# A change to a kernel

A Trainium2 kernel in Tile. Each change is traced through the code before it is run; then its result is given, and at the end why.

## The inputs

From the reference program:

~~~python
D_MODEL = 1024
BATCH = 1
SEQ = 256
DEPTH = 2
GRID_W = 64
CTX_LEN = 256
HEAD_DIM = 64
ROPE_THETA = 10000.0
EPS = 1e-6
N_SUB = 3
N_MOD = 3 * N_SUB
D_FF = 2816
S5_WIDTH = D_MODEL // 2
S5_GROUP = 16
S5_GROUPS = S5_WIDTH // S5_GROUP
S5_STATE = 64
S5_MIN_STEP = 1e-3
S5_MAX_STEP = 1e-1
GA_HEADS = (D_MODEL // 2) // HEAD_DIM
GA_KV = GA_HEADS // 4
AB_IN = S5_WIDTH + (GA_HEADS + 2 * GA_KV) * HEAD_DIM
Q_BLOCK = 128
WIN_HEADS = D_MODEL // HEAD_DIM
WIN_KV = WIN_HEADS // 4
WINDOW = 128
WIN_BLOCK = 128
WIN_IN = (WIN_HEADS + 2 * WIN_KV) * HEAD_DIM
N_EVEN = (DEPTH + 1) // 2
N_ODD = DEPTH // 2
kernel_name = 'hybrid_s5_gqa_swa_macaron_dit'
_drawn_inputs = setup_inputs
def setup_inputs(seed: int = 0) -> dict:
    key = jax.random.key(seed)
    ks = iter(jax.random.split(key, 32))
    f32 = jnp.float32
    def nrm(shape, scale):
        return scale * jax.random.normal(next(ks), shape, f32)
    d = D_MODEL
    g, p, hh = S5_GROUPS, S5_STATE, S5_GROUP
    return {
        'x': nrm((BATCH, SEQ, d), 1.0),
        'c': nrm((BATCH, d), 1.0),
        'ctx': nrm((BATCH, CTX_LEN, d), 1.0),
        'c_ctx': nrm((d,), 1.0),
        'mod_w': nrm((DEPTH, d, N_MOD * d), 0.5 * d ** -0.5),
        'mod_b': nrm((DEPTH, N_MOD * d), 0.01),
        'norm_g': 1.0 + nrm((DEPTH, N_SUB, d), 0.02),
        'ffn_wg': nrm((DEPTH, 2, d, D_FF), d ** -0.5),
        'ffn_wu': nrm((DEPTH, 2, d, D_FF), d ** -0.5),
        'ffn_wd': nrm((DEPTH, 2, D_FF, d), D_FF ** -0.5),
        'w_out': nrm((DEPTH, d, d), d ** -0.5),
        'qk_norm': 1.0 + nrm((DEPTH, 2, HEAD_DIM), 0.02),
        'ab_w_in': nrm((N_EVEN, d, AB_IN), d ** -0.5),
        's5_lam_re': -0.5 + nrm((N_EVEN, 2, g, p), 0.01),
        's5_lam_im': jnp.pi * jnp.arange(p, dtype=f32) + nrm((N_EVEN, 2, g, p), 0.01),
        's5_b_re': nrm((N_EVEN, 2, g, p, hh), (2 * hh) ** -0.5),
        's5_b_im': nrm((N_EVEN, 2, g, p, hh), (2 * hh) ** -0.5),
        's5_c_re': nrm((N_EVEN, 2, g, hh, p), p ** -0.5),
        's5_c_im': nrm((N_EVEN, 2, g, hh, p), p ** -0.5),
        's5_log_step': jax.random.uniform(next(ks), (N_EVEN, 2, g), f32,
                                          math.log(S5_MIN_STEP), math.log(S5_MAX_STEP)),
        's5_d': nrm((N_EVEN, S5_WIDTH), 1.0),
        's5_glu_w': nrm((N_EVEN, 2, S5_WIDTH, S5_WIDTH), S5_WIDTH ** -0.5),
        'win_w_in': nrm((N_ODD, d, WIN_IN), d ** -0.5),
        'win_sink': nrm((N_ODD, WIN_HEADS), 0.5),
    }
def setup_inputs(seed=0):
    import zlib
    import numpy as np
    out = dict(_drawn_inputs(seed))
    spreads = {}
    factors = {'mod_b': 5.682,
     'norm_g': 8.0,
     'qk_norm': 8.0,
     's5_lam_re': 64.0,
     's5_lam_im': 37.736,
     's5_b_re': 51.808,
     's5_b_im': 53.976,
     's5_c_re': 53.112,
     's5_c_im': 55.536,
     's5_log_step': 42.336,
     'win_sink': 8.0}
    for name, (base, spread) in spreads.items():
        noise = np.random.default_rng([zlib.crc32(name.encode()), seed]).standard_normal(out[name].shape)
        drawn = base * np.exp(spread * noise) if base else spread * noise
        out[name] = jnp.asarray(drawn.astype(out[name].dtype))
    for name, factor in factors.items():
        out[name] = (out[name] * factor).astype(out[name].dtype)
    return out
~~~

## The kernel

This version passes the check below. Parts that the changes do not touch are left out, as marked.

~~~python
import math
from contextlib import ExitStack
import numpy as np
import concourse.bass as bass
import concourse.tile as tile
from concourse import mybir
from concourse._compat import with_exitstack
from concourse.masks import make_identity
F32 = mybir.dt.float32
F32R = mybir.dt.float32r
BF16 = mybir.dt.bfloat16
AF = mybir.ActivationFunctionType
OP = mybir.AluOpType
AX = mybir.AxisListType
PSUM = bass.MemoryType.PSUM
DRAM = bass.MemoryType.DRAM
D = 1024
KT = D // 128
NTOK = 512
DFF = 2816
HD = 64
EPS = 1e-6
CTX, LAT = 0, 1
SPAN = [slice(0, 256), slice(256, 512)]
NEG = -1e30
def raw_ap(t, offset, pattern):
    return bass.AP(tensor=t.tensor, offset=t.offset + offset, ap=[list(p) for p in pattern])
@with_exitstack
def hybrid_kernel(ctx: ExitStack, tc: tile.TileContext, x, c, ctx_in, c_ctx, mod_w, mod_b, norm_g, ffn_wg, ffn_wu,
                  ffn_wd, w_out, qk_norm, ab_w_in, lam_re, lam_im, b_re, b_im, c_re, c_im, log_step, s5_d, glu_w,
                  win_w_in, win_sink, rope, out, dbg=None):
    nc = tc.nc
    V, S, G, T = nc.vector, nc.scalar, nc.gpsimd, nc.tensor
    dbg = dbg or {}
    def pool(name, bufs=1, **kw):
        return ctx.enter_context(tc.tile_pool(name=name, bufs=bufs, **kw))
    S5_TICKS = (0, 3, 7, 9, 12, 15, 17, 19)
    S5_LAG = (0, 3, 4, 6)
    QL = (1, 2, 2, 2)
    FK = (0, 1, 3, 6)
    MK = (0, 1, 5, 6)
    WK = (0, 1, 4, 6)
    QE = (1, 1, 1, 1)
    LOG = (6,)
    LOG = [(("wkv", 1), ("wq", 0, 0), ("wq", 0, 1), ("wq", 1, 0), ("wq", 1, 1), ("wo1", 0), ("wo1", 1))[i] for i in LOG]
    DM = (5,)
    MB = 1
    AE = (1, 1)
    TN = 1
    TG = 0
    ML = 1
    CN = 1
    PA = (1,)
    WU = 0
    MX = ()
    DP = (0, 0)
    TLS = (3, 3)
    SF = (1, 1)
    SO = 1
    MA = 2
    MW = 2
    AB1 = 6
    WA = 2
    IL = 0
    NW = (1, 2)
    LD = 3
    KC = 0
    QC = (0, 1, 0, 0)
    WX = 1
    WS = 2
    PG = 1
    ST = (1, 1)
    WK0 = 7
    RM = {(0,2):1,(1,0):1,(2,0):1,(2,2):1,(3,2):1,(4,0):1}
    FL = (1, 3)
    SPL = (1, 1, 1, 1)
    LT = 0
    GT = 3
    GN = 1
    AH = 26
    KL = ((3, 7), (1, 2), (2, 3), (1, 1))
    PB = (8, 6)
    TBB = 3
    SB = 1
    ctx.enter_context(tc.manual_schedule())
    const = pool("const")
    resid = pool("resid")
    hpool = pool("hpool")
    ring = pool("ring")
    tmp = pool("tmp")
    psum = pool("psum", space=PSUM)
    dram = pool("dram", space=DRAM)
    def ps(name, tag="mm", shape=(128, 512)):
        return psum.tile(list(shape), F32, name=name, tag=tag, bufs={"mm": 4, "tp": 2, "ms": 2}[tag])
    def tt(name, shape, tag=None, bufs=2, dtype=F32):
        return tmp.tile(list(shape), dtype, name=name, tag=tag or name, bufs=bufs)
    ident = const.tile([128, 128], F32, name="ident")
    make_identity(nc, ident)
    ones = const.tile([128, 1], F32, name="ones")
    V.memset(ones, 1.0)
    mhalf = const.tile([128, 1], F32, name="mhalf")
    V.memset(mhalf, -0.5)
    small = {}
    def small_loads():
        rowsA = tt("rowsA", [64, 128], tag="half", bufs=3)
        nc.sync.dma_start(rowsA[0:8], c_ctx.rearrange("(a b) -> a b", b=128))
        nc.scalar.dma_start(rowsA[8:16], c.rearrange("o (a b) -> (o a) b", b=128))
        nc.gpsimd.dma_start(rowsA[16:64], norm_g.rearrange("l s (a b) -> (l s a) b", b=128))
        small["rowsA"] = rowsA
        for l in range(2):
            rowsB = tt("rowsB", [72, 128], tag="hh2", bufs=3)
            nc.scalar.dma_start(rowsB, mod_b[l].rearrange("(a b) -> a b", b=128))
            small["rowsB", l] = rowsB
    colsA = const.tile([128, 64], F32, name="colsA")
    normg = colsA[:, 16:64].rearrange("p (l s k) -> p l s k", l=2, s=3)
    silc = const.tile([128, KT, 32], F32, name="silc")
    V.memset(silc, 0.0)
    one2 = const.tile([128, 2, 32], F32, name="one2")
# ... lines 119 to 121 left out
    modb = const.tile([128, 2, 9, KT], F32, name="modb")
    sel = const.tile([128, 2], F32, name="sel")
# ... lines 124 to 126 left out
    def small_cols():
        pA = ps("pA", "tp")
        T.transpose(pA[:, 0:64], small["rowsA"], ident[0:64, 0:64])
        V.tensor_copy(colsA, pA[:, 0:64])
        S.activation(silc[:, :, 0:2], colsA[:, 0:16].rearrange("p (s k) -> p k s", s=2), AF.Silu)
        for l in range(2):
            pB = ps("pB", "tp")
            T.transpose(pB[:, 0:72], small["rowsB", l], ident[0:72, 0:72])
            V.tensor_copy(modb[:, l], pB[:, 0:72].rearrange("p (j k) -> p j k", j=9))
    m = const.tile([128, 2, 9, KT, 2], F32, name="m")
    xT = resid.tile([128, KT, NTOK], F32, name="xT")
    class Operand:
        def __init__(self, name):
            self.name, self.t = name, [None, None]
            for half in range(2):
                self.renew(half)
        def renew(self, half, dtype=F32R):
            n = "%s%d" % (self.name, half)
            self.t[half] = hpool.tile([128, 2, 4, 256], dtype, name=n, tag=n)
            return self.t[half]
        def __getitem__(self, ix):
            return self.t[ix[2] // 4][ix[:2] + (ix[2] % 4,) + ix[3:]]
    hh, hl = Operand("hh"), Operand("hl")
    def both(p):
        return p.rearrange("p (a b) -> p a b", a=2)
    def tokens(t):
        return t // 2, slice((t % 2) * 128, (t % 2 + 1) * 128)
    bg = []
    lo_q = []
    def tick(hold=False):
        for _ in range(1):
            if not hold:
                flush()
            for _ in range(lo_rate[0]):
                if lo_q:
                    lo_q.pop(0)[1]()
            for g in list(bg):
                if next(g, "end") == "end":
                    bg.remove(g)
    lo_rate = [2]
    calm, calm_n = [], [CN]
    def calm_tick():
        tick()
        for _ in range(calm_n[0]):
            if calm and next(calm[0], "end") == "end":
                calm.pop(0)
    def drain(g):
        n = 0
        for _ in g:
            n += 1
        if g in bg:
            bg.remove(g)
    def split(dst_hi, dst_lo, src, eng=None):
        (S.copy if eng is None else eng.tensor_copy)(dst_hi, src)
        V.tensor_sub(dst_lo, src, dst_hi.bitcast(F32))
    RB = 3
# ... lines 183 to 185 left out
    def fetch():
        while st["fetched"] < len(plan) and st["fetched"] < st["released"] + RB:
            i = st["fetched"]
            kind, key, a, b, srcs = plan[i]
            raw = ring.tile([128, 2048], F32, name="raw", tag="raw", bufs=RB)
            rv = raw[:, 0:a * b].rearrange("p (a b) -> p a b", a=a)
            for dst, src in srcs(rv):
                nc.sync.dma_start(dst, src)
            raws[i] = rv
            st["fetched"] += 1
    def prep(upto):
        while st["prepped"] <= upto and st["prepped"] < st["fetched"]:
            i = st["prepped"]
            kind, key, a, b, srcs = plan[i]
            if kind != "w":
                st["prepped"] += 1
                continue
            hi = ring.tile([128, 2048], F32R, name="whi", tag="whi", bufs=2)
            lo = ring.tile([128, 2048], F32R, name="wlo", tag="wlo", bufs=2)
# ... lines 205 to 208 left out
            for j in range(np_):
                js = slice(j * a // np_, (j + 1) * a // np_)
                S.copy(v[0][:, js], raw[:, js])
                lo_q.append((i, lambda eng=G if key in LOG else V, js=js, v=v, raw=raw, a=a: lo_part(js, v, raw, a, eng)))
            prepped[i] = v
            st["prepped"] += 1
    def lo_part(js, v, raw, a, eng):
        eng.tensor_sub(v[1][:, js], raw[:, js], v[0][:, js].bitcast(F32))
        if js.stop == a:
            st["released"] += 1
            fetch()
    def lo_done(i):
        while lo_q and lo_q[0][0] <= i:
            lo_q.pop(0)[1]()
    def run_mods(n=None):
        while st["cur"] < len(plan) and plan[st["cur"]][0] == "m" and n != 0:
            n = None if n is None else n - 1
            i = st["cur"]
            fetch()
            mod_chunk(plan[i][1], raws.pop(i))
            st["cur"] += 1
            st["released"] += 1
            fetch()
    def ahead():
        i = st["cur"]
        while i < len(plan) and plan[i][0] != "w":
            i += 1
        prep(i)
    def use_raw(key):
        fetch()
        i = next(i for i in raws if plan[i][1] == key)
        return raws.pop(i)
    def done_raw():
        st["released"] += 1
        fetch()
    def use(key, pre=True, mods=True):
        if mods:
            run_mods()
        while plan[st["cur"]][0] == "s":
            st["cur"] += 1
        i = st["cur"]
        assert plan[i][1] == key, (plan[i][1], key)
        fetch()
        prep(i)
        lo_done(i)
        st["cur"] += 1
        if pre:
            ahead()
        return prepped.pop(i)
    def w_spec(key, w, r0, nr, c0, ncol):
        plan.append(("w", key, nr, ncol, lambda rv: [
            (rv, w[r0:r0 + nr * 128, c0:c0 + ncol].rearrange("(k p) n -> p k n", p=128))]))
    def m_spec(l, j, ch):
        plan.append(("m", (l, j, ch), 2, 1024, lambda rv: [
            (rv, mod_w[l, ch * 256:(ch + 1) * 256, j * D:(j + 1) * D].rearrange("(k p) n -> p k n", p=128))]))
    def m0_spec(j, cb):
        plan.append(("m", (0, j, -1 - cb), 8, 256, lambda rv: [
            (rv, mod_w[0, :, j * D + cb * 256:j * D + (cb + 1) * 256].rearrange("(k p) n -> p k n", p=128))]))
    def spread(specs, mods):
        ml = [(l, j, ch) for l, j in mods for ch in range(4)]
        n = len(specs)
        done = 0
        for i, sp in enumerate(specs):
            w_spec(*sp)
            want = max(min(i + 1, 4), (len(ml) * (i + 1) + n - 1) // n)
            while done < min(want, len(ml)):
                m_spec(*ml[done])
                done += 1
    FG = ((0, 6), (6, 6), (12, 6), (18, 4))
# ... lines 278 to 291 left out
    def mm3(o, lhs, rhs, start, stop):
        T.matmul(o, lhs[0], rhs[0], start=start, stop=False)
        T.matmul(o, lhs[0], rhs[1], start=False, stop=False)
        T.matmul(o, lhs[1], rhs[0], start=False, stop=stop)
    mod_ps, mod_done = {}, set()
    def mod_finish(l, j, kt, pm, tag="sm"):
        sm = tt("sm", [128, 256], tag=tag, bufs=1 if tag == "sm" else 3)
        V.tensor_copy(sm, pm[:, 0:256])
        pending.append(lambda: mod_finish2(l, j, kt, sm, pm))
    pending = []
    def flush():
        while pending:
            pending.pop(0)()
    def mod_finish2(l, j, kt, sm, pm):
# ... lines 306 to 324 left out
        for k in range(k0, k1):
            mod_done.add((l, j, k))
    def mod_chunk(key, raw):
        l, j, ch = key
        if ch == 0:
            flush()
        if ch < 0:
            cb = -1 - ch
            pm = ps("pm", "mm" if j == 7 else "ms")
            for kk in range(2):
                for g in range(4):
                    T.matmul(pm[32 * g:32 * g + 32, 0:256], silc[:, g * 2 + kk, :], raw[:, g * 2 + kk, :],
                             start=kk == 0, stop=kk == 1, tile_position=(0, 32 * g))
            mod_finish(l, j, (2 * cb, 2 * cb + 2), pm, "hh2" if j else "sm")
            return
        if ch == 0:
            mod_ps[l, j] = ps("pm", "ms")
        pm = mod_ps[l, j]
        for kk in range(2):
            k = ch * 2 + kk
            for g in range(4):
                T.matmul(pm[32 * g:32 * g + 32, 0:256], silc[:, k, :], raw[:, kk, g * 256:(g + 1) * 256],
                         start=k == 0, stop=k == KT - 1, tile_position=(0, 32 * g))
        if ch == 3:
            mod_finish(l, j, (0, KT), pm)
# ... lines 350 to 352 left out
        raw, ma = {}, {}
        def load(i):
            if i < len(items):
                j, c0, k = items[i]
                raw[i] = alloc("mraw", i)
                nc.sync.dma_start(raw[i], mod_w[l, k * 128:(k + 1) * 128, j * D + c0 * width:j * D + (c0 + 1) * width])
# ... lines 359 to 382 left out
    def mod_alloc(hid):
        return lambda name, i: hid.tile([128, 1024], F32, name=name, tag=name, bufs={"mraw": 3, "ma": 2}[name])
    acc, sq_late = {}, {}
    def sq_part(d, s_):
        if s_ in sq_late:
            G.tensor_add(acc[s_], acc[s_], sq_late.pop(s_))
        if d == 0:
            acc[s_] = tt("acc%d" % s_, [128, 256], bufs=1)
            S.activation(acc[s_], xT[:, d, SPAN[s_]], AF.Square)
            return
        sq = tt("sq", [128, 256], tag="half", bufs=3)
        S.activation(sq, xT[:, d, SPAN[s_]], AF.Square)
        sq_late[s_] = sq
    def norm_gen(l, s, s_, wait=NW, lag=1):
        for _ in range(wait[0]):
# ... lines 398 to 412 left out
        for _ in range(wait[1]):
# ... lines 414 to 437 left out
        def __init__(self, l, s, streams=(CTX, LAT), wait=NW, lag=1):
            self.k = {s_: -1 for s_ in streams}
            self.g = {s_: self.run(l, s, s_, (wait[0] + (len(streams) == 2 and wait[0] > 0 and s_ == LAT), wait[1]), lag)
                      for s_ in streams}
        def run(self, l, s, s_, wait, lag):
            for k in norm_gen(l, s, s_, wait, lag):
                if k is not None:
                    self.k[s_] = k
                yield
        def start(self, s_):
            bg.append(self.g[s_])
        def need(self, s_, k):
            while self.k[s_] < k:
                next(self.g[s_])
            if k == KT - 1 and self.g[s_] in bg:
                bg.remove(self.g[s_])
        def need_both(self, k):
            for s_ in (CTX, LAT):
                next(self.g[s_])
            for s_ in (CTX, LAT):
                self.need(s_, k)
    def residual(d, psrc, l, j, s_):
        if (l, j, d) not in mod_done:
            flush()
        assert (l, j, d) in mod_done
        sl = SPAN[s_]
        V.scalar_tensor_tensor(xT[:, d, sl], psrc, m[:, l, j, d, s_:s_ + 1], xT[:, d, sl], op0=OP.mult, op1=OP.add)
    def hidden_post(hid, pg, pu, w):
        sg = tt("sg", [128, 512], tag="full", bufs=3)[:, 0:w]
        S.activation(sg, pg, AF.Silu)
        def rest(pu=pu):
            hm = tt("hm", [128, 512], tag="h", bufs=2)[:, 0:w]
            V.tensor_mul(hm, sg, pu)
            a = hid.tile([128, w], F32R, name="ahi", tag="ahi", bufs=7)
            b = hid.tile([128, w], F32R, name="alo", tag="alo", bufs=7)
            split(a, b, hm)
            return a, b
        return rest
# ... lines 476 to 557 left out
                    def part(e, f):
                        es = slice(e * 128, (e + 1) * 128)
                        mm3(pds[e], (cd[0][:, f, es], cd[1][:, f, es]), hidden[f], f == 0, f == n - 1)
# ... lines 561 to 582 left out
                def part(s_, d, fs):
                    cd = cds[d // 4]
                    es = slice((d % 4) * 128, (d % 4 + 1) * 128)
                    if (s_, d) not in pds:
                        pds[s_, d] = ps("pd")
                    for f in fs:
                        mm3(pds[s_, d][:, 0:256], (cd[0][:, f, es], cd[1][:, f, es]),
                            (hidden[f][0][:, SPAN[s_]], hidden[f][1][:, SPAN[s_]]), f == 0, f == n - 1)
# ... lines 591 to 603 left out
    def ffn_last(l, i, nm, hid, gB, xo):
        NP = DFF // 256
# ... lines 606 to 659 left out
    gains = const.tile([128, 2, 2, 64], F32, name="gains")
    rp = const.tile([128, 2, 64], F32, name="rp")
    ropeC = const.tile([128, 2, 2, 64], F32, name="ropeC")
    ropeS = const.tile([128, 2, 2, 64], F32, name="ropeS")
    def attn_loads():
        nc.gpsimd.dma_start(gains, raw_ap(qk_norm, 0, [[0, 128], [1, 256]]).rearrange("p (l z d) -> p l z d", l=2, z=2))
        nc.gpsimd.dma_start(sinkb[:, 0], raw_ap(win_sink, 0, [[0, 128], [1, 16]]))
        nc.gpsimd.dma_start(rp, rope.rearrange("(t p) z -> p t z", p=128))
    def rope_tables(l):
        for z in range(2):
            for hf in range(2):
                hs = slice(hf * 32, hf * 32 + 32)
                ho = slice(32 - hf * 32, 64 - hf * 32)
                G.tensor_mul(ropeC[:, z, :, hs], rp[:, :, 0:32], gains[:, l, z, None, hs].to_broadcast([128, 2, 32]))
                G.tensor_mul(ropeS[:, z, :, hs], rp[:, :, 32:64], gains[:, l, z, None, ho].to_broadcast([128, 2, 32]))
            G.tensor_scalar(ropeS[:, z, :, 0:32], ropeS[:, z, :, 0:32], -1.0, None, op0=OP.mult)
    masks = const.tile([128, 3, 128], BF16, name="masks")
    sinkb = const.tile([128, 2, 16], F32, name="sinkb")
    def win_masks():
        mf = tt("mf", [128, 2, 128], tag="half", bufs=3)
        G.memset(mf, 0.0)
        G.affine_select(mf[:, 0], mf[:, 0], pattern=[[-1, 128]], base=0, channel_multiplier=1,
                        compare_op=OP.is_ge, fill=NEG)
        G.affine_select(mf[:, 1], mf[:, 1], pattern=[[1, 128]], base=0, channel_multiplier=-1,
                        compare_op=OP.is_ge, fill=NEG)
        G.tensor_copy(masks[:, 0:2], mf)
        G.tensor_copy(masks[:, 2], ident)
        G.tensor_scalar(sinkb[:, 1], sinkb[:, 0], -1.0, None, op0=OP.mult)
    scr = const.tile([128, 1], F32, name="scr")
    def warm(f):
        S.activation(scr, ones, f)
# ... lines 691 to 710 left out
    def q_gen(ap, psrc, l, t, qT, h0, tok, rq, lag=1, eng=V, wait=1, ce=V):
        y, ss = rope_from(psrc, 8, l, 0, t, eng)
        for _ in range(wait):
# ... lines 714 to 718 left out
        for i0 in (0, 4):
            hl = ap.tile([128, 4, 2, 64], F32R, name="qhl", tag="qhl", bufs=2 if l == 0 else 4)
            split(hl[:, :, 0], hl[:, :, 1], y[:, i0:i0 + 4], ce)
            hls.append(hl)
        for _ in range(lag):
# ... lines 724 to 731 left out
    def k_gen(ap, psrc, nh, l, t, kTh, kTl, tok, lag=(1, 1)):
        y, ss = rope_from(psrc, nh, l, 1, t)
        G.tensor_scalar(ss, ss, 1.0 / HD, EPS, op0=OP.mult, op1=OP.add)
        r = tt("hr", [128, nh])
        G.tensor_tensor(r, ss, mhalf.to_broadcast([128, nh]), op=OP.pow)
        for _ in range(lag[0]):
            yield
        V.tensor_mul(y, y, r[:, :, None].to_broadcast([128, nh, 64]))
        hls = []
        for i0 in range(0, nh, 2):
            hl = ap.tile([128, 2, 4, 64], F32R, name="khl", tag="P", bufs=PB[l])
            yy = y[:, i0:i0 + 2, None, :].to_broadcast([128, 2, 2, 64])
            (S.copy if KC & 1 + l else V.tensor_copy)(hl[:, :, 0:2], yy)
            V.tensor_sub(hl[:, :, 2:4], yy, hl[:, :, 0:2].bitcast(F32))
            hls.append(hl)
        for _ in range(lag[1]):
            yield
        for i0 in range(0, nh, 2):
            pt = ps("pkt", "tp")
            for i in range(2):
                for z in range(2):
                    T.transpose(pt[:, (z * 2 + i) * 128:(z * 2 + i + 1) * 128],
                                hls[i0 // 2][:, i, 2 * z:2 * z + 2].rearrange("p a d -> p (a d)").bitcast(F32), ident)
            S.copy(kTh[:, i0:i0 + 2, tok], pt[:, 0:256].rearrange("p (h q) -> p h q", h=2))
            S.copy(kTl[:, i0:i0 + 2, tok], pt[:, 256:512].rearrange("p (h q) -> p h q", h=2))
        ready.add(("k", l, tok.start))
    def attention(ap, units, qT, rq, kTh, kTl, v, dst, pt_slots, mask=None, sinkb=None, pbufs=4):
# ... lines 759 to 780 left out
        def softmax(u, kvl, prev):
            if (u, kvl) in state:
# ... lines 783 to 792 left out
                P = []
                for i in range(2):
                    p = ap.tile([128, 512], F32, name="P", tag="P", bufs=pbufs)
# ... lines 796 to 813 left out
        def transposes(u, kvl):
            P, sm = state[u, kvl]
            nkb = units[u][3]
            pts = pt_slots[pt_n[0] % len(pt_slots)]
            pt_n[0] += 1
            for i in range(2):
                pt = ps("ppt", "tp")
                for kb in range(nkb):
                    T.transpose(pt[:, kb * 128:(kb + 1) * 128], P[i][:, kb * 128:(kb + 1) * 128], ident)
                S.copy(pts[:, 0:nkb, i * 128:(i + 1) * 128], pt[:, 0:nkb * 128].rearrange("p (b q) -> p b q", b=nkb))
            state[u, kvl] = pts
        def values(u):
            qcol, kvp, hg0, nkb, msk = units[u]
            po = ps("po", "ms")
            for kb in range(nkb):
                for kvl in range(2):
                    kv = kvp * 2 + kvl
                    T.matmul(po[kvl * 64:kvl * 64 + 64, 0:256], v[:, kb, kv * 64:kv * 64 + 64], state[u, kvl][:, kb, :],
                             start=kb == 0, stop=kb == nkb - 1, tile_position=(0, kvl * 64))
            for i in range(2):
                hi, lo = dst(u, i)
                V.tensor_copy(hi, po[:, i * 128:(i + 1) * 128])
                V.tensor_sub(lo, po[:, i * 128:(i + 1) * 128], hi.bitcast(F32))
# ... lines 837 to 853 left out
    at_d = dram.tile([4, 128, 2, 1024], F32, name="at_d")
    me_d = dram.tile([4, 128, 2, 2, 2, 3, 128], F32, name="me_d")
    tab_d = dram.tile([2, 128, 2, 1024], F32, name="tab_d")
    tp_d = dram.tile([240, 512], F32, name="tp_d")
    u_d = dram.tile([512, 512], F32, name="u_d")
    def me_ap(blk, z):
        return me_d[blk // 2][:, blk % 2].rearrange("p e b z n -> p (e b) z n")[:, :, z, :]
    rho8 = const.tile([128, 32], F32, name="rho8")
    def s5_prep(pp):
        def pt_(name, shape, tag=None, bufs=1):
            return pp.tile(list(shape), F32, name=name, tag=tag or name, bufs=bufs)
        E = G
        def cmul(orr, oi, ar, ai, br, bi, t, e=None, t2=None, e2=None):
            e = e or E
            t2, e2 = t if t2 is None else t2, e2 or e
            e.tensor_mul(orr, ar, br)
            e.tensor_mul(t, ai, bi)
            e.tensor_sub(orr, orr, t)
            e2.tensor_mul(oi, ar, bi)
            e2.tensor_mul(t2, ai, br)
            e2.tensor_add(oi, oi, t2)
        dma = nc.sync.dma_start
        late = []
        def out_dma(dst, src):
            late.append((dst, src))
        def flush_dma():
            while late:
                dma(*late.pop(0))
# ... lines 882 to 891 left out
        for _ in range(6):
# ... lines 893 to 911 left out
        W = [128, 96]
# ... lines 913 to 928 left out
        for _ in range(3):
# ... lines 930 to 936 left out
        MAGIC = 12582912.0
# ... lines 938 to 945 left out
        lim = float(np.nextafter(np.float32(math.pi), np.float32(0)))
        V.tensor_scalar(th, th, lim, -lim, op0=OP.min, op1=OP.max)
        yield
        S.activation(sn, th, AF.Sin)
# ... lines 950 to 1005 left out
        def load_b(r):
            btt = pt_("bt", [128, 2, 16, 16], tag="CB0")
            for z, src in enumerate((b_re, b_im)):
                dma(btt[:, z], raw_ap(src, r * 32768, [[16, 128], [2048, 16], [1, 16]]))
            return btt[:, 0], btt[:, 1]
        def load_c(r):
            crs = []
            for z, src in enumerate((c_re, c_im)):
                cr = pt_("cr%d" % z, [128, 4, 2, 64], tag="Et%d" % z)
                for dup in range(2):
                    dma(cr[:, :, dup, :], raw_ap(src, r * 32768, [[64, 128], [8192, 4], [1, 64]]))
                crs.append(cr)
            return crs
        crs = load_c(0)
        def tables():
            for q0 in range(0, 32, 8):
                tb = pt_("tb", [128, 2, 8, 64], tag="m4")
                G.memset(tb[:, 0, :, 0:1], 1.0)
                G.memset(tb[:, 1, :, 0:1], 0.0)
                for z in range(2):
                    G.tensor_copy(tb[:, z, :, 1], us[0][z][:, q0:q0 + 8])
                for i in range(1, 6):
                    mm_ = 1 << i
                    for c0 in (0, 4) if i == 5 else (0,):
# ... lines 1030 to 1032 left out
                        bb_ = [us[i][z][:, q0 + c0:q0 + c0 + n, None].to_broadcast([128, n, mm_]) for z in range(2)]
                        cmul(tb[:, 0, qs, mm_:2 * mm_], tb[:, 1, qs, mm_:2 * mm_], tb[:, 0, qs, 0:mm_], tb[:, 1, qs, 0:mm_],
                             bb_[0], bb_[1], ttm)
                        if i > 1 and c0 == 0:
                            yield
                r, qq = divmod(q0, 16)
                G.dma_start(tab_d[r][:, :, qq * 64:(qq + 8) * 64], tb.rearrange("p z q c -> p z (q c)"))
                yield
        tg = tables()
        for _ in range(TG):
# ... lines 1043 to 1045 left out
        X, Y = pwr[:, :, st], pwi[:, :, st]
# ... lines 1047 to 1051 left out
        KS = []
# ... lines 1053 to 1056 left out
        LAG = 2
        for r in range(2):
# ... lines 1059 to 1063 left out
            CT = [pt_("CT%d" % z, [128, 512]) for z in range(2)]
# ... lines 1065 to 1071 left out
            CB = [pt_("CB%d" % z, [128, 16, 32]) for z in range(2)]
# ... lines 1073 to 1082 left out
            for blk in range(8 + LAG):
                flush_dma()
                if blk < 8:
                    q0 = blk * 2
                    sh4 = [128, 2, 8, 16]
                    A = [pt_("A%d" % z, sh4, bufs=LAG + 1) for z in range(2)]
# ... lines 1089 to 1131 left out
        for _ in tg:
            yield
        if DM:
            calm.append(mod_gen(0, DM, lambda name, i: pt_(name, [128, 512], tag="ats" if name == "mraw" else
                                                           ("CB0", "CB1", "pwr", "pwi")[i], bufs=2 if name == "mraw" else 1), 512))
        sh = pt_("shf", [16, 512], tag="te")
# ... lines 1138 to 1152 left out
        def mt_load(qd):
            mts[qd] = [pt_("mj%d" % z, [128, 4, 128], tag=("CT%d", "Et%d")[qd % 2] % z) for z in range(2)]
            for z in range(2):
                dma(mts[qd][z], raw_ap(tp_d[:, :], 64 * z * 512 + qd * 128, [[512, 128], [16 * 512, 4], [1, 128]]))
# ... lines 1157 to 1165 left out
            for hf in range(2):
                G.dma_start(me_ap(qd * 2 + hf, 0), Mg[:, 4 * hf:4 * hf + 4].rearrange("p g j h -> p g (j h)"))
            yield
            if qd < 2:
                mt_load(qd + 2)
        flush_dma()
    def ab_specs():
        w = ab_w_in[0]
        for i in range(2):
            w_spec(("abu", i), w, 0, KT, 256 * i, 256)
            for ch in (range(MA), range(MA, 4))[i]:
                m_spec(0, 6, ch)
        o = [(("abkv",), w, 0, KT, 1024, 256)]
        o += [(("abq", i), w, 512 * i, 4, 512, 512) for i in range(2)]
        for sp in o:
            w_spec(*sp)
        def at_spec(qd):
            plan.append(("s", ("at", qd), 2, 1024, lambda rv: [(rv, at_d[qd])]))
        def me_spec(i):
            plan.append(("s", ("me", i), 12, 128, lambda rv: [
                (rv.rearrange("p (f g) n -> p f (g n)", f=2),
                 me_d[i // 2][:, :, i % 2].rearrange("p f b z n -> p f (b z n)"))]))
        def mx_spec(ch):
            plan.append(("s", ("mx", ch), 8, 256, lambda rv: [
                (rv, mod_w[0, :, 7 * D + ch * 256:7 * D + (ch + 1) * 256].rearrange("(k p) n -> p k n", p=128))]))
        uses = [(S5_TICKS[2 * qd], 0, at_spec, qd) for qd in range(4)]
        uses += [(S5_TICKS[2 * (i // 2) + 1] + S5_LAG[3] + i % 2, 1, me_spec, i) for i in range(8)]
        uses += [(t, 2, mx_spec, ch) for ch, t in enumerate(MX)]
        for _, _, f, i in sorted(uses, key=lambda u: u[:2]):
            f(i)
        def wo_spec(kh, ch):
            def srcs(rv, cs_=slice(ch * 512, (ch + 1) * 512)):
                if kh == 0:
                    return [(rv, w_out[0, 0:512, cs_].rearrange("(k p) n -> p k n", p=128))]
                return [(rv[64 * kvl:64 * kvl + 64],
                         w_out[0, 512 + 256 * kvl:768 + 256 * kvl, cs_].rearrange("(k p) n -> p k n", p=64))
                        for kvl in range(2)]
            plan.append(("w", ("wo0", kh, ch), 4, 512, srcs))
        wo_spec(1, 0)
        def glu_srcs(z):
            return lambda rv: [(rv[64 * qe:64 * qe + 64, 2 * qp:2 * qp + 2],
                                glu_w[0, z, 256 * qp + 128 * qe:256 * qp + 128 * qe + 128].rearrange("(a f) n -> f a n", a=2))
                               for qp in range(2) for qe in range(2)]
        for z in range(2):
            plan.append(("w", ("glu", z), 4, 512, glu_srcs(z)))
# ... lines 1211 to 1213 left out
    def mixer_ab(nm, ap, nxt):
        U = ap.tile([128, 32, 64], F32, name="U", tag="U")
# ... lines 1216 to 1241 left out
        def u_load(cp):
            for j in range(8):
                nc.sync.dma_start(U[16 * j:16 * j + 16, 16 * cp:16 * cp + 16],
                                  raw_ap(u_d[:, :], cp * 131072 + j * 64, [[512, 16], [8192, 16], [1, 64]]))
        def s5_tab(n):
            qd, r = divmod(n, 2)
            tb = ap.tile([128, 2, 4, 64], F32, name="tbl", tag="tbl", bufs=TBB)
            nc.sync.dma_start(tb, tab_d[r][:, :, qd * 256:(qd + 1) * 256].rearrange("p z (q c) -> p z q c", q=4))
            return tb
        def s5_pe(n, at):
            qd, r = divmod(n, 2)
            psS = ps("psS", "ms", (128, 2, 4, 64))
            for q in range(4):
                for z in range(2):
                    for a in range(2):
                        T.matmul(psS[64 * a:64 * a + 64, z, q, :], at[:, r].rearrange("p (q z a n) -> p q z a n", q=4, z=2, a=2)[:, q, z, a],
                                 U[:, (qd * 4 + q) * 2 + a, :], start=True, stop=True, tile_position=(0, 64 * a))
            sb = ap.tile([128, 2, 4, 64], F32, name="Ssb", tag="Ssb", bufs=SB)
            S.copy(sb, psS)
            return sb
        def s5t(name, bufs=1):
            return ap.tile([128, 4, 64], F32, name=name, tag=name, bufs=bufs)
        s5 = {"tb": {}, "sb": {}, "uu": {}, "H": {}, "py": {}}
        def scan_order(t):
            return t.rearrange("p q (s c) -> p q s c", s=2)
        def chunk_order(t, r):
            t = t.rearrange("p q (s c) -> p q s c", s=2)
            return t[:, :, :, ::-1] if r else t
        def s5_rotate(n, z):
            r = n % 2
            sb, tb = s5["sb"][n], s5["tb"][n]
            co, si = tb[:, 0], tb[:, 1]
            if z == 0:
                s5["uu"][n] = ap.tile([128, 2, 4, 64], F32, name="uu", tag="uu", bufs=2)
            u_ = s5["uu"][n][:, z]
            t2 = tt("t2", [128, 4, 64], tag="sm", bufs=1)
            G.tensor_mul(scan_order(u_), chunk_order(sb[:, z], r), scan_order(co))
            G.tensor_mul(scan_order(t2), chunk_order(sb[:, 1 - z], r), scan_order(si))
            (G.tensor_sub if z else G.tensor_add)(u_, u_, t2)
            if z:
                s5["sb"].pop(n)
                qd = n // 2
                G.tensor_copy(rhoT[:, :, 1:64], rho8[:, r * 16 + qd * 4:r * 16 + qd * 4 + 4, None].to_broadcast([128, 4, 63]))
        def s5_scan(n, z):
            uu = s5["uu"][n]
            tb = s5["tb"][n]
            co, si = tb[:, 0], tb[:, 1]
            if z == 0:
                for i in range(2):
                    u_ = uu[:, i].rearrange("p q c -> p (q c)")
                    V.tensor_tensor_scan(u_, rhoT.rearrange("p q c -> p (q c)"), u_, 0.0, op0=OP.mult, op1=OP.add)
                s5["H"][n] = Hs[n % 4]
            H = s5["H"][n]
            if n % 2 == 0:
# ... lines 1296 to 1302 left out
            for a in range(2):
                hs = slice(64 * a, 64 * a + 64)
                for o_, i_ in outs:
                    op(H[64 * z:64 * z + 64, :, a, o_], pr_[hs, :, i_], t4[hs, :, i_])
            if z:
                s5["uu"].pop(n)
                s5["tb"].pop(n)
        def s5_half(qd, e):
            if e == 0:
                s5["py"][qd] = ps("py", "ms")
            py = s5["py"][qd]
            wt = use_raw(("me", qd * 2 + e)).rearrange("p (g z) n -> p g z n", z=3)
            for b in range(2):
                sl = slice((2 * e + b) * 128, (2 * e + b + 1) * 128)
                for z in range(3):
                    for hf in range(2):
                        gg_ = hf * 4 + e * 2 + b
                        lhs = s5["H"][2 * qd + z - 1][:, gg_ // 2, gg_ % 2] if z else U[:, qd * 8 + gg_]
                        T.matmul(py[64 * hf:64 * hf + 64, sl], lhs, wt[:, hf * 2 + b, z], start=z == 0, stop=z == 2,
                                 tile_position=(0, 64 * hf))
            done_raw()
        def s5_store(qd):
            qp, qe = divmod(qd, 2)
            if qe == 0:
                tg_ = ("qhl", "tbl")[qp]
                s5["yt", qp] = [ap.tile([128, 4, 2, 64], F32, name="yt", tag=tg_, bufs=(2, TBB)[qp]) for _ in range(2)]
            py = s5["py"].pop(qd).rearrange("p (s j h) -> p s j h", s=4, j=8)
            for jh in range(2):
                S.copy(s5["yt", qp][jh][:, :, qe].rearrange("p j (s h) -> p s j h", h=16), py[:, :, 4 * jh:4 * jh + 4])
        def s5_unit(n):
            if n % 2 == 0:
                s5["at"] = use_raw(("at", n // 2))
            s5["sb"][n] = s5_pe(n, s5["at"])
            if n % 2:
                done_raw()
        def gelu(qp, jh):
            pt = ps("pyt", "tp")
            for j in range(4):
                T.transpose(pt[:, j * 128:(j + 1) * 128], s5["yt", qp][jh][:, j].rearrange("p q f -> p (q f)"), ident)
            g = tt("ge", [128, 2, 256], tag="full", bufs=3)
            S.activation(g.rearrange("p a (j c) -> p a j c", j=4), pt.rearrange("p (j a c) -> p a j c", j=4, a=2),
                         AF.Gelu_apprx_tanh)
            if (qp, jh) == (0, 0):
                hh.renew(0), hl.renew(0)
            hi, lo = (z.t[0][:, jh, 2 * qp:2 * qp + 2] for z in (hh, hl))
            split(hi, lo, g, V if jh else None)
        events = {}
        def at_tick(t, f, *a):
            events.setdefault(t, []).append(lambda: f(*a))
        TU = S5_TICKS
        o_ = S5_LAG
        for q in range(4):
            t1 = TU[2 * q + 1]
            at_tick(t1 + o_[3], s5_half, q, 0)
            at_tick(t1 + o_[3] + 1, s5_half, q, 1)
            at_tick(t1 + o_[3] + 2, s5_store, q)
        for n in range(8):
            for z in range(2):
                at_tick(TU[n] + o_[1 + z], s5_scan, n, z)
        for n in range(8):
            for z in range(2):
                at_tick(TU[n] + 1 + z * o_[0], s5_rotate, n, z)
        for n in range(8):
            at_tick(TU[n], s5_unit, n)
        for n in range(8):
            at_tick(max(0, TU[n] - 2), lambda n: s5["tb"].update({n: s5_tab(n)}), n)
        def mod_raw(ch):
            mod_chunk((0, 7, -1 - ch), use_raw(("mx", ch)))
            done_raw()
        for ch, t in enumerate(MX):
            at_tick(t, mod_raw, ch)
        at_tick(AH, ahead)
        tg = TU[7] + o_[3] + GT
        for k in range(4):
            at_tick(tg + k // GN, gelu, k // 2, k % 2)
        def s5_gen():
            for t in range(max(events) + 1):
                for f in events.get(t, []):
                    f()
                yield
        Hs = [ap.tile([128, 4, 2, 64], F32, name="H%d" % i) for i in range(4)]
        for i in range(4):
            G.memset(Hs[i][:, :, :, (0, 31)[i % 2]:(1, 32)[i % 2]], 0.0)
        rhoT = ap.tile([128, 4, 64], F32, name="rhoT")
        G.memset(rhoT[:, :, 0:1], 0.0)
        u_load(0)
        kTh = ap.tile([128, 2, 512], F32R, name="kTh")
        kTl = ap.tile([128, 2, 512], F32R, name="kTl")
        v = ap.tile([128, 4, 128], F32, name="v")
        qT = ap.tile([128, 8, 512], F32R, name="qT", tag="big")
        ckv = use(("abkv",))
        for t in range(4):
            tk = slice(t * 128, (t + 1) * 128)
            pkv = ps("pkv")
            for k in range(KT):
                s_, tl = tokens(t)
                mm3(pkv[:, 0:256], (hh[:, s_, k, tl], hl[:, s_, k, tl]), (ckv[0][:, k], ckv[1][:, k]), k == 0, k == KT - 1)
            S.copy(v[:, t], pkv[:, 128:256])
            bg.append(k_gen(ap, pkv[:, 0:128], 2, 0, t - 2 if t >= 2 else None, kTh, kTl, tk))
            tick()
            if t == 1:
                u_load(1)
        sg_ = s5_gen()
        bg.append(sg_)
        rq = ap.tile([128, 4, 2, 8], F32, name="rq")
        cqs = {}
        for t in range(4):
            s_, tl = tokens(t)
            pq = ps("pq")
            for i in range(2):
                if t == 0:
                    cqs[i] = use(("abq", i), pre=i == 0)
                cq = cqs[i]
                for k in range(4):
                    kk = i * 4 + k
                    mm3(pq, (hh[:, s_, kk, tl], hl[:, s_, kk, tl]), (cq[0][:, k], cq[1][:, k]), kk == 0, kk == KT - 1)
                if i:
                    bg.insert(bg.index(sg_), q_gen(ap, pq, 0, t - 2 if t >= 2 else None, qT, 0, slice(t * 128, (t + 1) * 128), rq[:, t], QL[t]))
                tick()
        tick()
        units = [(slice(qt * 128, (qt + 1) * 128), 0, hg0, 4 if qt >= 2 else 2, None) for qt in range(4) for hg0 in (0, 2)]
        attention(ap, units, qT, rq, kTh, kTl, v,
                  lambda u, i: tuple(z[:, u // 4, 4 + units[u][2] + i, tokens(u // 2)[1]] for z in (hh, hl)),
                  [z[:, s_] for z in (hh.renew(0, F32), hl.renew(0, F32)) for s_ in (CTX, LAT)], pbufs=PB[0])
        gc = ap.tile([128, 2, 2, 4, 256], F32R, name="gc", tag="big")
        def cat(z, s_, k):
            return (hh, hl)[z][:, s_, k] if k >= 4 else gc[:, z, s_, k]
        def wo(pd, cw, c0, k, s_, first, last):
            mm3(both(pd) if s_ is None else pd, [w[:, k % 4, c0:c0 + 128] for w in cw],
                [cat(z, slice(None) if s_ is None else s_, k) for z in range(2)], first, last)
        wA = use(("wo0", 1, 0))
        pds = [ps("pwo") for _ in range(4)]
        for d in range(4):
            for k in range(4, 8):
                wo(pds[d], wA, d * 128, k, None, k == 4, False)
            tick()
        drain(sg_)
        cw = [use(("glu", z), pre=z == 0) for z in range(2)]
        for c2 in range(2):
# ... lines 1442 to 1475 left out
        def finish(d, pd, s_):
            residual(d, pd, 0, 5, s_)
            sq_part(d, s_)
            tick()
# ... lines 1480 to 1494 left out
    def win_specs():
        w = win_w_in[0]
        for i in range(2):
            w_spec(("wkv", i), w, 512 * i, 4, 1024, 512)
            for ch in (range(MW), range(MW, 4))[i]:
                m_spec(1, 5, ch)
        for hf in range(2):
            for i in range(2):
                w_spec(("wq", hf, i), w, 512 * i, 4, hf * 512, 512)
        for dp in range(4):
            def srcs(rv, cs_=slice(dp * 256, (dp + 1) * 256)):
                r = []
                for kvp in range(2):
                    for kvl in range(2):
                        r0 = kvp * 512 + kvl * 256
                        r.append((rv[64 * kvl:64 * kvl + 64, kvp * 4:kvp * 4 + 4, :],
                                  w_out[1, r0:r0 + 256, cs_].rearrange("(k p) n -> p k n", p=64)))
                return r
            plan.append(("w", ("wo1", dp), KT, 256, srcs))
    def mixer_win(nm, ap, nxt):
        kTh = ap.tile([128, 4, 512], F32R, name="kTh1")
        kTl = ap.tile([128, 4, 512], F32R, name="kTl1")
        v = ap.tile([128, 4, 256], F32, name="v1")
        qT = ap.tile([128, 16, 256], F32R, name="qT1")
        rq = ap.tile([128, 2, 2, 16], F32, name="rq1")
        ckv = [use(("wkv", 0), pre=MW == 0 or WA == 0)]
        pk = [ps("pkv1") for _ in range(4)]
        for s_ in (CTX, LAT):
# ... lines 1523 to 1537 left out
            for t in (0, 1) if s_ == CTX else (2, 3):
                S.copy(v[:, t], pk[t][:, 256:512])
                bg.append(k_gen(ap, pk[t][:, 0:256], 4, 1, t - 2 if t >= 2 else None, kTh, kTl,
                                slice(t * 128, (t + 1) * 128), KL[s_]))
        for hf in range(2):
            pq = [ps("pq1") for _ in range(2)]
            for i in range(2):
                cq = use(("wq", hf, i))
                for t in range(2):
# ... lines 1547 to 1550 left out
                    if i == 1:
                        bg.append(q_gen(ap, pq[t], 1, t, qT, hf * 8, slice(t * 128, (t + 1) * 128),
                                        rq[:, t, :, hf * 8:hf * 8 + 8], KL[2 + hf][t],
                                        (V, G)[QE[hf * 2 + t]], SPL[hf * 2 + t],
# ... lines 1555 to 1561 left out
        attention(ap, units, qT, rq, kTh, kTl, v,
                  lambda u, i: tuple(z[:, LAT, units[u][1] * 4 + units[u][2] + i, units[u][0]] for z in (hh, hl)),
                  [ap.tile([128, 4, 256], F32, name="pts%d" % i) for i in range(4)], mask=masks, sinkb=sinkb, pbufs=PB[1])
        fsl = [slice(0, 128), slice(128, 256)]
        m8 = []
        for name, n in (("kTh1", 2), ("kTl1", 2), ("qT1", 4)):
            mt = ap.tile([128, n, 1024], F32, name="m8", tag=name)
# ... lines 1569 to 1582 left out
        def xo_part(half):
            for t in range(2):
                for k in range(4):
                    T.transpose(pxs[half * 2 + t][:, k * 128:(k + 1) * 128],
                                xT[:, half * 4 + k, 256 + t * 128:256 + (t + 1) * 128], ident)
# ... lines 1588 to 1600 left out
    def dump(name):
        if name in dbg:
            nc.sync.dma_start(dbg[name], xT)
    f00 = ffn_specs(0, 0)
    for j in (0, 1):
        m0_spec(j, 0)
    w_spec(*f00[0])
    w_spec(*f00[1])
    for cb in range(1, 4):
        for j in (0, 1):
# ... lines 1611 to 1613 left out
    for l, i, j in ((0, 1, 8), (1, 0, 2)):
        for n, sp in enumerate(ffn_specs(l, i)):
            w_spec(*sp)
            for ch in ((0, 1, 2), (3,))[n] if n < 2 else ():
                m_spec(l, j, ch)
    win_specs()
    NP = DFF // 256
    for fp in range(NP + 1):
        if fp < NP:
            w_spec(("g", 1, 1, fp), ffn_wg[1, 1], 0, KT, fp * 256, 256)
            w_spec(("u", 1, 1, fp), ffn_wu[1, 1], 0, KT, fp * 256, 256)
        if fp:
            w_spec(("d", 1, 1, fp - 1), ffn_wd[1, 1], (fp - 1) * 256, 2, 0, 1024)
    small_loads()
    xnat = []
    for t in range(4):
        xnat.append(ring.tile([128, 2048], F32, name="xnat", tag="whi" if t < 2 else "wlo", bufs=2))
# ... lines 1631 to 1652 left out
    with tc.tile_pool(name="hid", bufs=1) as hid, tc.tile_pool(name="prep", bufs=1) as pp:
# ... lines 1654 to 1663 left out
        def nxt():
            drain(pg_)
            for g in calm:
                drain(g)
            calm.clear()
            calm_n[0] = 1
            return Norm(0, 1)
        nm = ffn(0, 0, nm, hid, nxt, whole=True)
    with tc.tile_pool(name="mix0", bufs=1) as ap:
        nm = mixer_ab(nm, ap, Norm(0, 2))
    dump("x1")
    with tc.tile_pool(name="hid2", bufs=1) as hid:
        def nxt(s_, tables=None):
            assert not calm
            if tables is not None:
                rope_tables(tables)
            return Norm(1, s_)
# ... lines 1681 to 1684 left out
    with tc.tile_pool(name="mix1", bufs=1) as ap:
        nm, pxs = mixer_win(nm, ap, lambda: Norm(1, 2, (LAT,), wait=(0, 1)))
    dump("x4")
    with tc.tile_pool(name="hid3", bufs=1) as hid:
        gB = hid.tile([128, 1024], F32, name="gB")
        xo = hid.tile([128, 2, 1024], F32, name="xo")
# ... lines 1691 to 1705 left out
_INS = ['x', 'c', 'ctx', 'c_ctx', 'mod_w', 'mod_b', 'norm_g', 'ffn_wg', 'ffn_wu', 'ffn_wd', 'w_out', 'qk_norm', 'ab_w_in',
        's5_lam_re', 's5_lam_im', 's5_b_re', 's5_b_im', 's5_c_re', 's5_c_im', 's5_log_step', 's5_d', 's5_glu_w',
        'win_w_in', 'win_sink']
_OUTS = [((1, 256, 1024), 'float32')]
def _rope_table():
    t = np.arange(256)
    inv = np.float32(10000.0) ** (-np.arange(16, dtype=np.float32) / np.float32(16))
    ang = np.concatenate([(t // 64).astype(np.float32)[:, None] * inv, (t % 64).astype(np.float32)[:, None] * inv], axis=1)
    return np.concatenate([np.cos(ang), np.sin(ang)], axis=1).astype(np.float32)
def kernel(**inputs):
# ... lines 1716 to 1720 left out
    for name, a in given:
        a = np.ascontiguousarray(a)
        arrays[f"in_{name}_dram"] = a
        args.append(nc.dram_tensor(f"in_{name}_dram", a.shape, mybir.dt.from_np(a.dtype), kind="ExternalInput").ap())
    for i, (shape, dtype) in enumerate(_OUTS):
        args.append(nc.dram_tensor(f"out_{i}_dram", shape, mybir.dt.from_np(np.dtype(dtype)), kind="ExternalOutput").ap())
# ... lines 1727 to 1731 left out
~~~

## The check

Each version is built for the chip and then run in the instruction-level simulator with its race detector on. The run must end, and the outputs must be finite and agree with the reference within bounds. A version can fail by a data race, a semaphore race, a deadlock, NaN or inf, wrong values, a read of memory that it has not written, or a refusal by the build. The simulator fills memory that was never written with NaN and refuses most reads of bytes that still belong to an earlier tile. Tile gives a tile its slot at its first write; tiles of one tag take their slots in the order in which the code first writes them, while other ready work may be reordered; a deadlock over slots is found when the kernel is built.

## Change 1, to the kernel above

~~~diff
--- before.py
+++ after.py
@@ -34,7 +34,7 @@
     dbg = dbg or {}
     def pool(name, bufs=1, **kw):
         return ctx.enter_context(tc.tile_pool(name=name, bufs=bufs, **kw))
-    S5_TICKS = (0, 3, 7, 9, 12, 15, 17, 19)
+    S5_TICKS = (1, 2, 4, 5, 7, 9, 11, 13)
     S5_LAG = (0, 3, 4, 6)
     QL = (1, 2, 2, 2)
     FK = (0, 1, 3, 6)
@@ -77,9 +77,9 @@
     LT = 0
     GT = 3
     GN = 1
-    AH = 26
+    AH = 25
     KL = ((3, 7), (1, 2), (2, 3), (1, 1))
-    PB = (8, 6)
+    PB = (6, 6)
     TBB = 3
     SB = 1
     ctx.enter_context(tc.manual_schedule())
@@ -1175,10 +1175,7 @@
             w_spec(("abu", i), w, 0, KT, 256 * i, 256)
             for ch in (range(MA), range(MA, 4))[i]:
                 m_spec(0, 6, ch)
-        o = [(("abkv",), w, 0, KT, 1024, 256)]
-        o += [(("abq", i), w, 512 * i, 4, 512, 512) for i in range(2)]
-        for sp in o:
-            w_spec(*sp)
+        w_spec(("abkv",), w, 0, KT, 1024, 256)
         def at_spec(qd):
             plan.append(("s", ("at", qd), 2, 1024, lambda rv: [(rv, at_d[qd])]))
         def me_spec(i):
@@ -1191,8 +1188,11 @@
         uses = [(S5_TICKS[2 * qd], 0, at_spec, qd) for qd in range(4)]
         uses += [(S5_TICKS[2 * (i // 2) + 1] + S5_LAG[3] + i % 2, 1, me_spec, i) for i in range(8)]
         uses += [(t, 2, mx_spec, ch) for ch, t in enumerate(MX)]
-        for _, _, f, i in sorted(uses, key=lambda u: u[:2]):
+        for n, (_, _, f, i) in enumerate(sorted(uses, key=lambda u: u[:2])):
             f(i)
+            if n == 0:
+                for i in range(2):
+                    w_spec(("abq", i), w, 512 * i, 4, 512, 512)
         def wo_spec(kh, ch):
             def srcs(rv, cs_=slice(ch * 512, (ch + 1) * 512)):
                 if kh == 0:
@@ -1324,7 +1324,7 @@
         def s5_store(qd):
             qp, qe = divmod(qd, 2)
             if qe == 0:
-                tg_ = ("qhl", "tbl")[qp]
+                tg_ = ("yt", "tbl")[qp]
                 s5["yt", qp] = [ap.tile([128, 4, 2, 64], F32, name="yt", tag=tg_, bufs=(2, TBB)[qp]) for _ in range(2)]
             py = s5["py"].pop(qd).rearrange("p (s j h) -> p s j h", s=4, j=8)
             for jh in range(2):
@@ -1391,6 +1391,8 @@
         v = ap.tile([128, 4, 128], F32, name="v")
         qT = ap.tile([128, 8, 512], F32R, name="qT", tag="big")
         ckv = use(("abkv",))
+        sg_ = s5_gen()
+        bg.append(sg_)
         for t in range(4):
             tk = slice(t * 128, (t + 1) * 128)
             pkv = ps("pkv")
@@ -1398,12 +1400,10 @@
                 s_, tl = tokens(t)
                 mm3(pkv[:, 0:256], (hh[:, s_, k, tl], hl[:, s_, k, tl]), (ckv[0][:, k], ckv[1][:, k]), k == 0, k == KT - 1)
             S.copy(v[:, t], pkv[:, 128:256])
-            bg.append(k_gen(ap, pkv[:, 0:128], 2, 0, t - 2 if t >= 2 else None, kTh, kTl, tk))
+            bg.insert(bg.index(sg_), k_gen(ap, pkv[:, 0:128], 2, 0, t - 2 if t >= 2 else None, kTh, kTl, tk))
             tick()
             if t == 1:
                 u_load(1)
-        sg_ = s5_gen()
-        bg.append(sg_)
         rq = ap.tile([128, 4, 2, 8], F32, name="rq")
         cqs = {}
         for t in range(4):
~~~

### Trace

1. The hunks, in order.
 - `S5_TICKS` becomes (1, 2, 4, 5, 7, 9, 11, 13), which moves nearly every S5 event.
 - `AH` 26→25 moves the `ahead` event. `PB[0]` 8→6 cuts the slots of tag "P" in mixer 0.
 - `ab_specs` puts the two `abq` entries after the first sorted entry, not before it.
 - `s5_store` moves the `qp == 0` "yt" tiles from tag "qhl" to a new tag "yt", 2 slots.
 - `sg_` starts before the kv loop, and `k_gen` is inserted in front of it.

2. Space. A P slot is 512·4 = 2048 bytes per partition, so two fewer save 4096. The new "yt" has 2 slots of 4·2·64·4 = 2048 bytes, which adds 4096. The total is unchanged.

3. Plan order. The sort keys give at0(1), at1(4), at2(7), me0(8), me1(9), at3(11), me2(11), me3(12), me4(15), me5(16), me6(19), me7(20). Counting from abkv = 0: at0 1, abq0 2, abq1 3, at1 4, at2 5, me0 6, me1 7, at3 8, me2 9, me3 10, me4–me7 11–14, first wo0 15. The inner `for i in range(2)` rebinds `i` only after `f(i)`, and each spec closes over its own parameter. `use(("abq", 0))` skips the "s" entry and meets its key. The assert closes.

4. Are raws present when used? Position p is fetched once released > p−3. Tick 4, at1: abkv, at0 and abq0 are released by then (the exact tick of abq0 depends on a left-out line, but two already suffice for position 4). Tick 8, me0: abkv, at0, abq0, abq1, at1 give 5, so positions through 7. Tick 11, me2: 8 released, through 10. Tick 20, me7: 14 released. `use_raw` finds its key each time.

5. U. Unit 0 at tick 1 reads U columns 0–7, from `u_load(0)`. Unit 4 at tick 7 reads column 16 on, from `u_load(1)`, written in code after tick 1. Closed.

6. Slots of "Ssb", "uu", "tbl". `Ssb` has one: rotate(0) and unit(1) fall on tick 2, and rotates are registered first. `uu` has two: rotates allocate at 2, 3, 5, 6, 8, 10, 12, 14 and last scans come at 5, 6, 8, 9, 11, 13, 15, 17; in the tie at 5 the scan is registered first. `tbl` has three: tables load at 0, 0, 2, 3, 5, 7, 9, 11. Table 3 at tick 3 waits for scan(0) at tick 5, written later, so the sync queue stalls. Scan(0) needs table 0, at0 and U, all issued on sync earlier, so this stall by itself closes no cycle.

7. `rhoT` is one tile. Rotate(n) writes it at TU[n]+1 and scan(n) reads it at TU[n]+3. Is it overwritten in between? Rotate(1) runs at 3 and scan(0) at 4, so scan(0) takes rotate(1)'s `rho8` columns 16–19, not 0–3; likewise scan(2) at 7 after rotate(3) at 6. The order is tracked, so this is no race; it is a logical error. Does it change numbers? `s5_log_step` is drawn in about [−6.9, −2.3] and multiplied by 42.336, giving about −292 to −97. If the step is its exponential, as the name says, it is near 1e-42 or less, and every decay rounds to 1. The wrong columns then hold the same value. The lines that form `rho8` are left out, so this stays a likely masked fault.

8. P with 6 slots. The win mixer already runs the same `attention` with `PB[1]` = 6 and two P tiles per step; each `khl` is also 2 KiB, four of them here. The body of `softmax` is partly left out; nothing printed shows a need for more than six.

9. Gelu. Its start is `tg = TU[7] + o_[3] + GT`: 19+6+3 = 28 before, 13+6+3 = 22 now. The first call runs `hh.renew(0), hl.renew(0)` and then `split(hi, lo, g, V if jh else None)`, whose first write is `S.copy` into the new `hh0`. `attention` is handed `[z[:, s_] for z in (hh.renew(0, F32), hl.renew(0, F32)) ...]` as its pt slots, so the older `hh0`/`hl0` tiles hold the transposed probabilities. Each Operand tag sits in `hpool` with bufs=1. Is attention finished by that tick?

10. Counting calls of `tick` from the kv loop: kv uses 0–3, the q loop 4–11, the single `tick()` is 12, attention starts at 13. Previously `sg_` began at call 4, so gelu came at call 32. Now `sg_` begins at call 0, so gelu comes at call 22, the tenth tick of attention.

11. The tick count inside `attention` is left out, but the passing code bounds it. After attention it runs `use(("wo0", 1, 0))`, position 15, which needs 13 releases, so only me6 and me7 may be outstanding. me5 was consumed at S5 tick 15+6+1 = 22, that is call 26. So attention covers calls 13 to at least 26: at least 14 ticks. It has 8 units of 2 kv halves, 16 steps of `transposes`. Gelu at call 22 therefore falls inside attention, with about ten of at least fourteen ticks gone; in the old schedule call 32 lay later.

12. Consequence. `transposes` for the remaining steps writes the old tile by `S.copy(pts[...])` and `values` reads it. The new `hh0` shares the only slot, so its first write waits for the old tile's last accessor. That write is a ScalarE copy standing ahead of the remaining `S.copy(pts...)` on the same queue; the Trainium skill's PSUM page states that ScalarE's queue is strict FIFO. The copy waits for values that wait for copies behind it. The kernel is under `manual_schedule`, so no printed line offers a reordering.

13. The `AH` event at 25 finds all raws released (tick 20) and both abq reads written by call 11, so `prep` of wo0 closes.

14. Forecast: a slot cycle on `hh0` between gelu's renewal and attention's pt slots, found at the build, comes first. The `rhoT` order is a second error, which this input probably hides. What remains uncertain is the left-out placement of ticks in `attention`.

Verdict before the run: it deadlocks (chance of passing: 10 in 100).

### Result

The version deadlocked.

~~~text
DeadlockException: Deadlock detected!
Tile hh0_5666 (needed by I-5668, InstTensorCopy from kernel.py::180) is waiting for a slot of tag 'hh0' (without tag= or offset=, a tile's tag is its name) of pool 'hpool' (bufs=1); all of that tag's slots are held by hh0_5241.
Tile raw_5841 (needed by I-5842, InstDMACopy from kernel.py::193) is waiting for a slot of tag 'raw' (without tag= or offset=, a tile's tag is its name) of pool 'ring' (bufs=3); all of that tag's slots are held by raw_5414, raw_5539, raw_5591.
Tile pyt_5696 (needed by I-5697, InstMatmult from kernel.py::1341) is waiting for a slot of tag 'tp' of pool 'psum' (bufs=2); all of that tag's slots are held by ppt_5679, ppt_5683.
If the tiles on a line above must be live at the same time, raise bufs= for their tag or give some of them another tag.
  line 1727, in kernel: with tile.TileContext(nc) as tc:
~~~

## Trying a fix

Steps 9 to 12 found it: `hh0_5666`, first written by the copy in `split`, waits for pt slot `hh0_5241`. `pyt_5696` and `raw_5841` likely wait behind that ScalarE copy. `GT` must restore call 32 under the earlier `sg_`; step 7's `rhoT` overwrite is also mended.

~~~diff
--- before.py
+++ after.py
@@ -76,5 +76,5 @@
     SPL = (1, 1, 1, 1)
     LT = 0
-    GT = 3
+    GT = 13
     GN = 1
     AH = 25
@@ -1281,6 +1281,4 @@
             if z:
                 s5["sb"].pop(n)
-                qd = n // 2
-                G.tensor_copy(rhoT[:, :, 1:64], rho8[:, r * 16 + qd * 4:r * 16 + qd * 4 + 4, None].to_broadcast([128, 4, 63]))
         def s5_scan(n, z):
             uu = s5["uu"][n]
@@ -1288,4 +1286,6 @@
             co, si = tb[:, 0], tb[:, 1]
             if z == 0:
+                rc = (n % 2) * 16 + (n // 2) * 4
+                G.tensor_copy(rhoT[:, :, 1:64], rho8[:, rc:rc + 4, None].to_broadcast([128, 4, 63]))
                 for i in range(2):
                     u_ = uu[:, i].rearrange("p q c -> p (q c)")
~~~

Gelu now starts at S5 tick 13+6+13 = 32, which is call 32, the call of the passing kernel; the S5 units stay early. Each scan fills `rhoT` just before reading it, with the same tile and no added space. The copy waits only for earlier code. The remaining risk is six P slots in the rest of attention, or the earlier `ahead` meeting a left-out line. Neither shows in the message, so a pass is likely. Chance of passing: 85 in 100.

The patched version passed the check.

The run confirms that gelu at call 32 clears the slot cycle, and that six P slots and `ahead` at call 25 pass this check; the patched version was not run on a chip. The patch cures the fault. That call 32 comes after the last use of the old `hh0` in attention rests on left-out lines and on the run, not on printed code. The patch gives up gelu's earlier start, while the S5 units stay early. The `rhoT` move is not proven: no run tested it alone, and step 7 thought that fault likely masked.

## Why change 1 failed

A tile on a one-slot tag can be written only after the last use of the tile that it replaces, so that use must not depend on work queued behind the write. The slot comes from `hpool` with bufs=1, and the Trainium skill's PSUM page calls ScalarE's queue strict FIFO.

Before the change, 19+6+3 = 28 ticks from call 4 put gelu at call 32, and that lateness protected these lines.

For `rhoT`, one tile filled by rotate(n) and read by scan(n) needs scan(n) to come before rotate(n+1). The old gaps between units, two or more ticks, gave that.

On a chip. The build stops while the instructions are being ordered, so no program exists and nothing reaches a chip.

The trace in hindsight. Steps 10 to 12 decided it, and the result bears them out. Attention's tick placement rested on left-out lines, and step 11 bounded it soundly from the position of wo0. Step 6's `tbl` stall is absent from the message. Step 7's order follows from the printed events, and the patched version removes it by filling `rhoT` inside `s5_scan`.

To carry over. When event ticks of an interleaved stream are advanced, recount the call at which each tile is renewed on a one-slot tag against the last use of the tile it replaces, and check whether that first write stands ahead, on an in-order queue, of work that the remaining uses of the old tile depend on.
